# A change to a kernel

A Trainium2 kernel in raw Bass. Each change is traced through the code before it is run; then its result is given, and at the end why.

## The inputs

From the reference program:

~~~python
D_MODEL = 1024
BATCH = 1
SEQ = 1024
DEPTH = 2
CTX_LEN = 256
GRID_W = 64
D_BRANCH = D_MODEL // 2
N_EVEN = (DEPTH + 1) // 2
N_ODD = DEPTH // 2
POOL_WINDOWS = (2, 4, 8, 16)
POOL_GROUP = D_BRANCH // len(POOL_WINDOWS)
SHORT_CONV_W = 3
RWKV_HEAD = 64
RWKV_HEADS = D_BRANCH // RWKV_HEAD
D_DECAY_LORA = 32
D_AAA_LORA = 32
D_GATE_LORA = 96
CONF_CONV_W = 31
EVEN_IN = 6 * D_BRANCH
ODD_IN = 8 * D_BRANCH
NORM_EPS = 1e-6
LNX_EPS = 64e-5
CONF_LN_EPS = 1e-5
_first_inputs = first_inputs
_narrow_inputs = first_inputs
DEPTH_2 = 1
N_ATT_HEADS = 8
ATT_HEAD_DIM = 64
ATT_WIDTH = N_ATT_HEADS * ATT_HEAD_DIM
KV_LATENT = 128
IDX_HEADS = 4
IDX_DIM = 64
TOPK_MAX = 256
Q_BLOCK = 128
N_MLP_GROUPS = 8
MLP_GROUP_DIM = 64
MLP_WIDTH = N_MLP_GROUPS * MLP_GROUP_DIM
CHUNK = 128
MIX_WIDTH = ATT_WIDTH + MLP_WIDTH
D_FF = 2816
DEEPNORM_ALPHA = float((2 * DEPTH_2) ** 0.25)
DEEPNORM_BETA = float((8 * DEPTH_2) ** -0.25)
LN_EPS = 1e-5
_first_inputs_2 = second_inputs
def setup_inputs(seed=0):
    out = dict(first_inputs(seed))
    for name, value in second_inputs(seed + 1).items():
        if name != "x":
            out[name + "_2"] = value
    return out
def setup_inputs(seed=0):
    import zlib
    import numpy as np
    out = dict(_drawn_inputs(seed))
    spreads = {}
    factors = {'kv_norm_g_2': 2.745}
    for name, (base, spread) in spreads.items():
        noise = np.random.default_rng([zlib.crc32(name.encode()), seed]).standard_normal(out[name].shape)
        drawn = base * np.exp(spread * noise) if base else spread * noise
        out[name] = __import__('jax').numpy.asarray(drawn.astype(out[name].dtype))
    for name, factor in factors.items():
        out[name] = (out[name] * factor).astype(out[name].dtype)
    return out
~~~

## The kernel

This version passes the check below. Parts that the changes do not touch are left out, as marked.

~~~python
from contextlib import ExitStack, contextmanager
import itertools
import concourse.bass as bass
import numpy as np
from concourse import mybir
P = 128
D = 1024
KD = D // P
SEQ = 1024
CTX = 256
T = SEQ + CTX
DB = 512
JB = DB // P
# ... lines 14 to 27 left out
HALF = 64
# ... lines 29 to 42 left out
        self.base = 0
class Link:
# ... lines 45 to 51 left out
    def fori(self, n, per):
        self.sem.base += self.here
        self.here = 0
        with self.eng.Fori(0, n) as i:
            self.loop = i * per
            yield i
# ... lines 58 to 63 left out
def program(nc, A):
# ... lines 65 to 79 left out
    S_R, S_K, S_V, S_KK, S_LD0, S_A0, S_LD1, S_A1 = range(8)
    with root:
# ... lines 82 to 131 left out
        class Totals:
            def __init__(self, ctx, name, chunks, squares, groups, acc=None):
                self.chunks, self.squares, self.groups = chunks, squares, groups
                width = max(self.span(gi)[1] for gi in range(len(groups)))
                self.acc = sb(ctx, f"{name}_totals", [P, chunks[-1][0] + chunks[-1][1]]) if acc is None else acc
# ... lines 137 to 218 left out
        def in_turn(n_tiles, prepare, finish, primed=False, following=None):
            if not primed:
                for m in range(2):
                    prepare(m)
            yield
            for m in range(n_tiles):
                if m + 2 < n_tiles:
                    prepare(m + 2)
                finish(m)
                if m + 2 >= n_tiles and following:
                    prepare(m + 2)
                yield
# ... lines 231 to 236 left out
        class Cut:
            def __init__(self, src, parts, kt, chunks):
                self.src, self.parts, self.kt, self.chunks = src, parts, kt, chunks
            def count(self, c, k):
                return c * self.kt + k + 1
            def on_sp(self, sp):
                pass
            def on_pe(self, pe):
                pass
            def on_pool(self, pool):
                pass
            def lead_act(self, act):
                pass
            def lead_dve(self, dve):
                pass
            def await_rows(self, act, c, k):
                pass
# ... lines 254 to 259 left out
            def on_dve(self, dve, cs):
                for c in cs:
                    t, w = self.chunks[c]
                    for k in range(self.kt):
                        dve.wait_ge(high_ready.h, high_ready.base + self.count(c, k))
# ... lines 265 to 269 left out
        class LoadedCut(Cut):
            PIECES = ((0, 2, 0, 512), (2, 4, 0, 512), (4, 8, 0, 512), (0, 4, 512, T), (4, 8, 512, T))
            def on_sp(self, sp):
                for n, (k, end, t, stop) in enumerate(self.PIECES):
# ... lines 274 to 284 left out
        class Norm(Cut):
            def __init__(self, std, name, chunks, eps, centre, gain, bias, in_place, early):
# ... lines 287 to 289 left out
                self.early, self.t_buf, self.ahead = early, None, {}
            def at(self, q):
                return q.base + self.ahead.get(q, 0)
# ... lines 293 to 402 left out
            def on_act(self, act):
                for c, (t, w) in enumerate(self.chunks):
# ... lines 405 to 407 left out
                    for k in range(KD):
                        act.wait_ge(scaled.h, self.at(scaled) + self.count(c, k))
                        high = self.parts.high[:, k, t:t + w]
                        if self.bias is None:
# ... lines 412 to 418 left out
            def low(self, dve, c, k):
                t, w = self.chunks[c]
                dve.wait_ge(high_ready.h, high_ready.base + self.count(c, k))
                low, high = self.parts.low[:, k, t:t + w], self.parts.high[:, k, t:t + w]
                if self.bias is None:
# ... lines 424 to 443 left out
            def early_act(self, act, i, total):
# ... lines 445 to 449 left out
                elif i == 9:
# ... lines 451 to 464 left out
            def on_pool(self, pool):
                if not self.in_place or self.bias is None:
                    return
                for c, (t, w) in enumerate(self.chunks):
                    for k in range(KD):
                        pool.wait_ge(parts_ready.h, parts_ready.base + self.count(c, k))
                        x = xT[:, k, t:t + w]
                        nc.gpsimd.tensor_scalar(x, x, self.bias(k, c), None, ALU.add).then_inc(pool_step.h, 1)
            def await_bias(self, dve, k):
                if self.in_place and self.bias is not None:
                    dve.wait_ge(pool_step.h, pool_step.base + self.count(len(self.chunks) - 1, k))
            def end(self):
# ... lines 477 to 480 left out
                if self.in_place and self.bias is not None:
                    pool_step.base += n * KD
        def combine_stage(name, ring, w_dram, rhs, chunks, groups, update, squares, norm, primed, following, cut=Cut):
            items = [(gi, m) for gi in range(len(groups)) for m in range(KD)]
            n_items = len(items)
            with ExitStack() as ctx:
# ... lines 487 to 490 left out
                with nc.Block(name) as block:
# ... lines 492 to 500 left out
                    def _(act):
# ... lines 502 to 508 left out
                        next(steps)
# ... lines 510 to 515 left out
                    def _(dve):
# ... lines 517 to 530 left out
                        next(steps)
# ... lines 532 to 537 left out
                    def _(pe):
# ... lines 539 to 543 left out
                        for i, (gi, m) in enumerate(items):
# ... lines 545 to 547 left out
                            for c in groups[gi]:
                                t, w = chunks[c]
                                def ready(k):
                                    pe.wait_ge(parts_ready.h, parts_ready.base + head.count(c, k))
# ... lines 552 to 569 left out
        def deepnorm_update(m, t, w, at, alpha=ALPHA):
            x = xT[:, m, t:t + w]
            return nc.vector.scalar_tensor_tensor(x, x, alpha, PS[:, at:at + w], ALU.mult, ALU.add)
        def in_e_stage(ring, parts, head, following):
# ... lines 574 to 598 left out
            with ExitStack() as ctx:
# ... lines 600 to 611 left out
                with nc.Block("in_e") as block:
# ... lines 613 to 639 left out
                    def _(pe):
                        def product(m, c):
# ... lines 642 to 647 left out
                            def ready(k):
                                pe.wait_ge(parts_ready.h, parts_ready.base + head.count(c, k))
# ... lines 650 to 677 left out
                    def _(act):
                        def finish(m):
# ... lines 680 to 687 left out
                            elif q == VB:
# ... lines 689 to 691 left out
                            elif q == GB:
                                act.wait_ge(ya_ready.h, ya_ready.base + 3 * i + 3)
                                act.dma_start(y_out[i], ya).then_inc(ya_stored.h, 16)
                            elif q == ZB:
# ... lines 696 to 699 left out
                        next(steps)
# ... lines 701 to 709 left out
                    def _(dve):
# ... lines 711 to 720 left out
                        def finish(m):
# ... lines 722 to 752 left out
                            elif q == GC:
# ... lines 754 to 767 left out
                            elif q == GB:
# ... lines 769 to 771 left out
                            elif q == ZB:
# ... lines 773 to 785 left out
                        next(steps)
# ... lines 787 to 820 left out
        def mix_stage():
            NH = 2 * JB
            COPIES = 64 + NH
            with ExitStack() as ctx:
# ... lines 825 to 861 left out
                LOUT = (S_LD0, S_LD1, S_A0, S_A1)
                with nc.Block("mix") as block:
# ... lines 864 to 1028 left out
                    def _(pe):
                        def low_rank(j):
                            pe.wait_ge(M["mixed"], 3 * j + 3)
                            for c, (t, w) in enumerate(PAD_CHUNKS):
                                for n in range(2):
                                    lo = HALF * n
                                    last = nc.tensor.matmul(PS[lo:lo + HALF, t:t + w], low1[:, j, lo:lo + HALF],
# ... lines 1036 to 1108 left out
                                if i % 6 == 3:
                                    gate(j, 1)
                                    bonus_sums(j - 1)
                            spread(j)
                        bonus_sums(JB - 1)
            loaded.base += 32
            for q in u_in:
                q.base += 16
            for q in gz_in:
                q.base += 32
            for q in gz_stored + bon_stored:
                q.base += 16 * (JB // 2)
            for q in (bon_part, bon_made, bon_summed, bon_ready):
                q.base += JB
        def scan_stage():
# ... lines 1124 to 1131 stand in the diff
            T_DONE = 2 * 2 + 2 * 4 * (LEVELS - 1)
            X_DONE = 2 * 2 + 2 * 4 * (LEVELS - 2)
            XT_DONE = 2 * 4 * LEVELS
            M_STRICT, M_INCL, M_PAIR_T, M_EYE, M_QUAD, M_LEVELS = range(6)
            T_V, T_A, T_B, T_K = range(4)
            halves = [slice(0, HALF), slice(HALF, P)]
            with ExitStack() as ctx:
                tin = sb(ctx, "scan_tin", [P, 12, JB, P])
                AR = sb(ctx, "AR", [P, 2, 2, JB, NC, 2, HALF])
                Bc = sb(ctx, "Bc", [P, JB, NC, 2, HALF])
                Kc = sb(ctx, "Kc", [P, JB, NC, 2, HALF])
                Vc = sb(ctx, "Vc", [P, JB, NC, 2, HALF])
                cum = sb(ctx, "cum", [P, 2, JB, P])
                cex = sb(ctx, "cex", [P, 2, JB, P])
                E1 = sb(ctx, "E1", [P, 2, JB, P])
# ... lines 1147 to 1164 left out
                names = ("cum_ready", "exp_ready", "prepared", "v_ready", "transposed", "tok_ready", "products", "masked",
# ... lines 1166 to 1169 left out
                scan_stored, scan_in_sem = stored[0], slot_in[0]
                reset_in = slot_in[1]
                ld_in, akk_in, rkv_in = landed[0:2], landed[2], landed[3]
                kab = v("k_a", 0, 4).unsqueeze(2).to_broadcast([P, JB, P])
                units = [(j, h, d) for j in range(JB) for h in range(2) for d in range(2)]
                def own_half(c, d):
                    return c if d == 0 else 1 - c
                def tokens(c, d):
                    return halves[own_half(c, d)]
                def two_banks(b, w=512):
                    return PS[:, b * 512:(b + 2) * 512].rearrange("p (b n) -> p b n", b=2)[:, :, 0:w]
                def unit_at(j, h):
                    return h * JB + j
                def all_turns(body):
                    for g in range(LAST + 1):
                        body(g, g % 2, None if g < CTX_TURNS else g - CTX_TURNS)
                with nc.Block("scan") as block:
                    @block.sync
                    def _(sp):
# ... lines 1189 to 1208 stand in the diff
                        sp.dma_start(masks[:, :, :], A["masks"]).then_inc(loaded.h, 16)
                        load_first(5, S_A0, 1, fwd, akk_in)
                        load_first(3, S_KK, 1, fwd, akk_in)
                        load_first(11, S_A1, 1, bwd, akk_in)
                        load_first(9, S_KK, 1, bwd, akk_in)
                        load_first(0, S_R, 3, fwd, rkv_in)
                        load_first(6, S_R, 3, bwd, rkv_in)
                        sp.wait_ge(S["transposed"], 2)
                        load_turn(CTX_AT + P, CTX_AT)
                        for n in range(MAIN_TURNS):
                            turn = CTX_TURNS + n - 1
                            sp.wait_ge(S["transposed"], 8 * turn + 2)
                            load_turn(n * P, SEQ - P - n * P, 8 * turn + 2, turn * PRODUCTS)
                    @block.vector
# ... lines 1223 to 1237 stand in the diff
                                at0, at1 = plog[:, p, 0, d], plog[:, p, 1, d]
                                wide = lambda x: x.unsqueeze(3).to_broadcast([P, JB, NC, HALF])
                                link(nc.vector.tensor_tensor_scan(
                                    c.rearrange("p j t -> p (j t)"), reset[:, :, :].rearrange("p j t -> p (j t)"),
                                    decay.rearrange("p j t -> p (j t)"), 0.0, ALU.mult, ALU.add))
                                yield
# ... lines 1244 to 1249 stand in the diff
                                    link(nc.vector.tensor_copy(at1, q4(ce)[:, :, :, 32:33].squeeze(3)))
                                    link(nc.vector.tensor_tensor(at0, q4(c)[:, :, :, 63:64].squeeze(3), at1,
                                                                 ALU.subtract))
                                    yield
                                    link(nc.vector.tensor_tensor(q4(c), wide(at1), q4(ce), ALU.subtract))
                                f_in = fold[:, p, :, d]
                                first, second = d, 1 - d
                                link(nc.vector.tensor_tensor(f_in[:, 0], plog[:, 1 - p, 1, d, :, second],
                                                             at0[:, :, first], ALU.add))
# ... lines 1259 to 1265 stand in the diff
                                f = lambda q: tin[:, 6 * d + q]
                                part = Kc[:, :].rearrange("p j c d t -> p (j c d t)")[:, d * 512:d * 512 + 512]\
                                    .rearrange("p (j t) -> p j t", j=JB)
                                link(nc.vector.scalar_tensor_tensor(part, f(aa), -1.0, kab, ALU.add, ALU.mult))
                                nc.vector.tensor_tensor(f(aa), f(kk), f(aa), ALU.mult)
                                yield
                                if g == 0:
                                    dve.wait_ge(rkv_in.h, rkv_in.base + 32)
                                link(nc.vector.scalar_tensor_tensor(f(k_), part, 1.0, f(k_), ALU.add, ALU.mult))
                                yield
                            for d in range(2):
                                dve.wait_ge(S["exp_ready"], g * 2 + (d + 1))
                                for c in ((slice(0, NC),), (1, 0))[d]:
                                    q = c if d == 0 else 1 - c
                                    f = lambda x: x.rearrange("p j (q t) -> p j q t", q=NC)[:, :, q]
                                    nc.vector.tensor_tensor(Kc[:, :, c, d], f(tin[:, 6 * d + k_]), f(cum[:, d]),
                                                            ALU.mult)
                                    nc.vector.tensor_tensor(Bc[:, :, c, d], f(tin[:, 6 * d + aa]), f(cum[:, d]),
                                                            ALU.mult)
                                    yield
                                    nc.vector.scalar_tensor_tensor(AR[:, p, 0, :, c, d], f(tin[:, 6 * d + kk]), -1.0,
                                                                   f(E1[:, d]), ALU.mult, ALU.mult)
                                    last = nc.vector.tensor_tensor(AR[:, p, 1, :, c, d], f(tin[:, 6 * d + r]),
# ... lines 1289 to 1299 stand in the diff
                            def decayed(dst, c, b):
                                strict_incl = masks[:, M_STRICT:M_INCL + 1].rearrange("p q t -> p (q t)")
                                return nc.vector.copy_predicated(
                                    dst[:, c], strict_incl.unsqueeze(1).to_broadcast([P, 2 * JB, P]).bitcast(mybir.dt.int32),
                                    PS[:, b * 512:(b + 2) * 512].rearrange("p (u t) -> p u t", t=P))
                            def pairs_turned(c, b):
                                src = PS[:, b * 512:(b + 2) * 512].rearrange("p (u t) -> p u t", t=HALF)
                                return nc.vector.copy_predicated(
                                    XT0[:, c], masks[:, M_PAIR_T].unsqueeze(1).to_broadcast([P, 2 * JB, HALF])
                                    .bitcast(mybir.dt.int32), src[:, 0::2])
                            def pairs(c):
                                return nc.vector.transpose(X0[:, c].rearrange("p u t -> p (u t)"),
                                                           XT0[:, c].rearrange("p u t -> p (u t)"))
                            for c in range(NC):
                                dve.wait_ge(S["products"], g * PRODUCTS + 4 * (c + 1))
                                decayed(LMB, c, 4 * c)
# ... lines 1316 to 1318 left out
                            for lv in range(1, LEVELS + 1):
                                for c in range(NC):
                                    dve.wait_ge(S["t_done"], g * T_DONE + (2 + 2 * c if lv == 1 else
                                                                           4 + 8 * (lv - 2) + 4 * c + 4))
                                    if lv == 1:
                                        m = masks[:, M_QUAD].unsqueeze(1).to_broadcast([P, 2 * JB, HALF])
                                        ins = nc.vector.tensor_tensor(
                                            TT[:, c], bank(2 + 2 * c).rearrange("p (u t) -> p u t", t=HALF), m,
                                            ALU.mult)
                                    else:
                                        at = M_LEVELS + 2 * (lv - 2)
                                        m = masks[:, at:at + 2].unsqueeze(2).to_broadcast([P, 2, JB, HALF])
                                        by_head = lambda x: x.rearrange("p h (j t) -> p h j t", j=JB)
                                        ins = nc.vector.tensor_tensor(
                                            TT[:, c].rearrange("p (h j) t -> p h j t", h=2),
                                            by_head(two_banks(2 + 2 * c, 256)), m, ALU.mult)
                                    ins.then_inc(S["t_ready"], 1)
# ... lines 1336 to 1341 stand in the diff
                                pass
                            for c in range(NC):
                                dve.wait_ge(S["uv_ready"], g * NC + (c + 1))
                                dve.wait_ge(S["sa_done"], g * (4 * NC) + (4 * c + 4))
                                nc.vector.tensor_tensor(SA[:, c].rearrange("p (h u) t -> p h (u t)", h=2),
                                                        two_banks(0, 256),
                                                        UV[:, c].rearrange("p (h u) t -> p h (u t)", h=2),
# ... lines 1349 to 1354 stand in the diff
                                                             st.rearrange("p d j v -> p d (j v)"), two_banks(2, 256),
                                                             ALU.add))
# ... lines 1357 to 1362 stand in the diff
                    def _(act):
                        link = Link(act, act_step)
                        def exponentials(g, p, d):
                            act.wait_ge(S["cum_ready"], g * 2 + (d + 1))
                            link(nc.scalar.activation(E1[:, d], cex[:, d], ACT.Exp, scale=-EXP_HALF))
                            yield
                            link(nc.scalar.activation(cex[:, d], cum[:, d], ACT.Exp, scale=-EXP_HALF))
                            yield
                            nc.scalar.activation(cum[:, d], cum[:, d], ACT.Exp, scale=EXP_HALF)
                            yield
                            nc.scalar.activation(fold[:, p, :, d], fold[:, p, :, d], ACT.Exp, scale=-EXP_HALF)\
                                .then_inc(S["exp_ready"], 1)
                        def copy_turned(g, p, lo, hi):
                            for n in range(lo, hi):
                                act.wait_ge(S["transposed"], g * 8 + (n + 1))
                                nc.scalar.activation(tok[:, p, n // 2, n % 2].rearrange("p j k -> p (j k)"), bank(6 + n % 2),
# ... lines 1379 to 1388 left out
                        for d in range(2):
                            for _ in exponentials(0, 0, d):
                                pass
# ... lines 1392 to 1394 left out
                        def body(g, p, out):
                            last = g == LAST
                            exps = [iter(()) if last else exponentials(g + 1, 1 - p, d) for d in range(2)]
# ... lines 1398 to 1401 left out
                            def keep_turned(lo, hi):
                                if not last:
                                    copy_turned(g + 1, 1 - p, lo, hi)
                            for lv in range(1, LEVELS + 1):
                                for c in range(NC):
                                    by_head = lambda x: x[:, c].rearrange("p (h j) t -> p h (j t)", h=2)
                                    xt_n = g * XT_DONE + (8 * (lv - 1) + 4 * c + 4)
                                    if lv == 1:
                                        move(flat(X, c), bank(2 + 2 * c), "x_done", g * X_DONE + (2 + 2 * c), "x_ready")
                                        act.wait_ge(S["xt_done"], xt_n)
                                        nc.scalar.activation(by_head(XT)[:, 0], bank(6 + c, 256), ACT.Copy)
                                        nc.scalar.activation(by_head(XT)[:, 1], bank(3 + 2 * c, 256), ACT.Copy)\
                                            .then_inc(S["xt_ready"], 1)
                                    elif lv < LEVELS:
                                        move(by_head(X), two_banks(2 + 2 * c, 256), "x_done",
                                             g * X_DONE + (4 + 8 * (lv - 2) + 4 * c + 4), "x_ready")
                                        move(flat(XT, c), bank(6 + c), "xt_done", xt_n, "xt_ready")
                                    else:
                                        move(by_head(XT), two_banks(2 + 2 * c, 256), "xt_done", xt_n, "xt_ready")
                                    if lv == 2:
                                        move(flat(AKV, c), bank(c), "akv_done", g * (2 * NC) + (2 * c + 2), "akv_ready")
                                    if lv in (3, 4):
                                        for _ in range(2):
                                            next(exps[lv - 3], None)
                                for e in exps[0:max(lv - 2, 0)]:
                                    for _ in e:
                                        pass
                            for c in range(NC):
                                move(WT[:, c].rearrange("p d j t -> p d (j t)"), two_banks(2 + 2 * c, 256), "wt_done",
                                     g * (4 * NC) + (4 * c + 4), "wt_ready")
                                move(flat(UV, c), bank(6 + c), "uv_done", g * (2 * NC) + (2 * c + 2), "uv_ready")
                            if out:
                                act.wait_ge(scan_stored.h, out * 32 + scan_stored.base)
                            for c in range(NC):
                                keep_turned(4 * c, 4 * c + 2)
                                if out is not None:
                                    act.wait_ge(S["o_done"], out * (4 * NC) + (4 * c + 4))
                                    for d in range(2):
                                        nc.scalar.activation(osb[:, d, :, tokens(c, d)],
                                                             bank(4 + d, 256, c * 256).rearrange("p (j t) -> p j t", j=JB),
                                                             ACT.Copy).then_inc(o_ready.h, 1)
                                keep_turned(4 * c + 2, 4 * c + 4)
                            if out is None:
# ... lines 1445 to 1453 left out
                    def _(pool):
                        def join_values(g):
                            if g:
                                pool.wait_ge(scan_in_sem.h, g * LOADS + scan_in_sem.base)
# ... lines 1458 to 1466 left out
                        def body(g, p, out):
                            if g != LAST:
# ... lines 1469 to 1471 left out
                    def _(pe):
                        def turn_over(g, p, lo, hi):
                            if lo == 0:
# ... lines 1475 to 1477 left out
                            for n in range(lo, hi):
# ... lines 1479 to 1487 left out
                        def body(g, p, out):
                            last_turn = g == LAST
# ... lines 1490 to 1504 left out
                            def spread(place, src, lhsT, rhs_, done):
                                for j, h, d in units:
                                    u, at = unit_at(j, h), halves[src(h, d)]
                                    b, n, to = place(h, d)
                                    ins = nc.tensor.matmul(bank(b, HALF, (n + j) * HALF)[halves[to]], lhsT[at, u],
# ... lines 1510 to 1514 left out
                            def t_products(lv, c):
                                if lv == 1:
# ... lines 1517 to 1519 left out
                                if lv == 2:
                                    pe.wait_ge(S["xt_ready"], g * (2 * LEVELS) + (c + 1))
                                pe.wait_ge(S["x_ready"], g * (2 * (LEVELS - 1)) + (2 * (lv - 2) + c + 1))
                                spread(lambda h, d: (2 + 2 * c + h, 0, d ^ h), same, LMB[:, c, :, 0:HALF], X[:, c], "t_done")
                            def x_products(lv, c):
                                if lv == 1:
# ... lines 1526 to 1528 left out
                                else:
                                    pe.wait_ge(S["xt_ready"], g * (2 * LEVELS) + (2 * (lv - 2) + c + 1))
                                pe.wait_ge(S["t_ready"], g * (2 * LEVELS) + (2 * (lv - 1) + c + 1))
                                if lv == 1:
# ... lines 1533 to 1535 left out
                                elif lv < LEVELS:
# ... lines 1537 to 1540 left out
                            decayed_products(0, Bc, 0, "products")
                            if out is not None:
                                pe.wait_ge(o_ready.h, o_ready.base + out * 4)
                            decayed_products(1, Bc, 4, "products")
                            pe.wait_ge(S["masked"], g * MASKED + 1)
                            decayed_products(0, Kc, 0, "products")
# ... lines 1547 to 1552 left out
                            decayed_products(1, Kc, 0, "products")
                            x_products(1, 1)
                            for lv in range(2, LEVELS + 1):
                                for c in range(NC):
                                    t_products(lv, c)
                                if lv == 2:
# ... lines 1559 to 1563 left out
                                for c in range(NC):
                                    x_products(lv, c)
# ... lines 1566 to 1579 left out
                            for c in range(NC):
# ... lines 1581 to 1595 left out
                                if out is not None:
# ... lines 1597 to 1611 left out
                                pe.wait_ge(S["sa_ready"], g * NC + (c + 1))
                                if not end:
                                    across(2, lambda j, h, d: tok[halves[d], p, T_B, c, j, halves[h]],
                                           lambda j, h, d: SA[halves[d], c, unit_at(j, h)], "u_done", True, start=False)
                                if out is not None:
                                    pe.wait_ge(S["r_done"], out * (2 * NC) + (2 * c + 2))
                                    across(o_bank, lambda j, h, d: tok[halves[d], p, T_V, c, j, halves[h]],
                                           lambda j, h, d: LMK[halves[d], c, unit_at(j, h), HALF:P], None, False,
                                           start=False, stop=False, at=c * 256)
                                    across(o_bank, lambda j, h, d: SA[halves[d], c, unit_at(j, h)],
                                           lambda j, h, d: LMB[halves[d], c, unit_at(j, h), HALF:P], "o_done", True,
                                           start=False, at=c * 256)
                                if not last_turn:
                                    turn_over(g + 1, 1 - p, 4 * c + 2, 4 * c + 4)
                        all_turns(body)
# ... lines 1627 to 1633 stand in the diff
            pool_step.base += 4
            stored[0].base += 32 * MAIN_TURNS
            o_ready.base += 4 * MAIN_TURNS
        def rwkv_out_stage(yT, ring, following):
            OF, OB, BON, GZ = range(4)
            NH = 2 * JB
            turns = [(c, j) for c in range(2) for j in range(JB)]
            row_in, side_in = landed, slot_in
            rows_added, rows_centred, rows_kept, heads_summed = norm_done, mean_done, sq_done, sum_done
            heads_spread, rows_scaled = cen_done, y_ready
            with ExitStack() as ctx:
                tin = sb(ctx, "ro_tin", [P, JB, 4, SEQ])
                o = sb(ctx, "ro_o", [P, JB, SEQ])
                sq = sb(ctx, "ro_sq", [P, 2, SEQ])
                rstd = sb(ctx, "ro_rstd", [NH, SEQ])
# ... lines 1649 to 1758 left out
        def in_o_stage(ring, parts, head):
# ... lines 1760 to 1777 left out
            with ExitStack() as ctx:
# ... lines 1779 to 1786 left out
                with nc.Block("in_o") as block:
# ... lines 1788 to 1797 left out
                    def _(pe):
                        def product(m, c):
# ... lines 1800 to 1805 left out
                            def ready(k):
                                pe.wait_ge(parts_ready.h, parts_ready.base + head.count(c, k))
# ... lines 1808 to 1831 left out
                    def _(act):
                        def finish(m):
# ... lines 1834 to 1871 left out
                            elif kind == "silu":
# ... lines 1873 to 1875 left out
                        next(steps)
# ... lines 1877 to 1899 left out
                    def _(dve):
                        def taps():
                            for j in range(JB):
                                nc.vector.tensor_scalar(cv[:, j, :], h[:, j, :], v("conf_dw_w", 4 * HALF_TAPS + j),
                                                        v("conf_dw_b", j), ALU.mult, ALU.add).then_inc(conv_done.h, 1)
                                yield
                                done = 1
                                for tap in range(TAPS):
# ... lines 1908 to 1917 left out
                                    yield
# ... lines 1919 to 1928 left out
                        def finish(m):
# ... lines 1930 to 1939 left out
                            elif kind == "out":
# ... lines 1941 to 1947 left out
                        next(steps)
                        head.on_dve(dve)
                        taken = 0
                        for m, _ in enumerate(steps):
                            ready = TAPS * (min(m + 1, 2 * JB) // 2)
                            for _ in range(min(TAPS_A_TILE, ready - taken)):
                                next(conv)
# ... lines 1955 to 1994 left out
        def ffn_stage(name, ring, w_up, w_down, head, norm, is_last, following):
# ... lines 1996 to 2013 left out
            biased_in = head.bias is not None
# ... lines 2015 to 2040 left out
            with ExitStack() as ctx:
# ... lines 2042 to 2051 left out
                norm.ahead = head.counts()
# ... lines 2053 to 2063 left out
                def await_slot(eng, q, w):
# ... lines 2065 to 2068 left out
                    elif j >= 7:
                        eng.wait_ge(prod.h, prod.base + 4 + (j - 7) // 2 + 1)
                    elif j >= 3:
# ... lines 2072 to 2080 left out
                def row(part, o, i):
                    return (hh if part is xh else hl)[:, i] if o is None else part[:, o, i]
# ... lines 2083 to 2112 left out
                with nc.Block(name) as block:
                    @block.sync
                    def _(sp):
# ... lines 2116 to 2141 left out
                        if is_last:
                            for c, (t, w) in enumerate(MAIN_CHUNKS):
                                for k in range(1, KD, 2):
                                    sp.wait_ge(biased_rows.h, biased_rows.base + (KD if biased_in else 0) + norm.count(c, k))
# ... lines 2146 to 2168 left out
                    def _(pe):
# ... lines 2170 to 2185 left out
                        def product(q, i):
# ... lines 2187 to 2193 left out
                            elif i < 4 and q == N_PLAIN:
# ... lines 2195 to 2241 left out
                        for i in range(2 * KD):
# ... lines 2243 to 2247 left out
                            elif i >= 3:
# ... lines 2249 to 2260 left out
                    def _(act):
                        def x_part(o, i, n):
                            high, bias = row(xh, o, i), row_bias(o, i)
                            if bias is None:
# ... lines 2265 to 2294 left out
                        for k in range(KD):
                            act.wait_ge(scaled.h, head.at(scaled) + head.count(0, k))
# ... lines 2297 to 2303 left out
                        for k in range(KD):
                            act.wait_ge(scaled.h, head.at(scaled) + head.count(1, k))
# ... lines 2306 to 2359 left out
                        def biased(c):
                            t, w = MAIN_CHUNKS[c]
                            for k in range(KD):
                                act.wait_ge(scaled.h, norm.at(scaled) + norm.count(c, k))
# ... lines 2364 to 2379 left out
                    def _(dve):
                        def x_rest(o, i, n):
                            dve.wait_ge(x_high.h, x_high.base + n + 1)
                            high, low, bias = row(xh, o, i), row(xl, o, i), row_bias(o, i)
                            if bias is None:
# ... lines 2385 to 2459 left out
                        dve.wait_ge(scaled.h, head.at(scaled) + head.count(1, KD - 1))
# ... lines 2461 to 2481 left out
                        for q in QUADS:
                            m = 0
                            for i in range(7):
# ... lines 2485 to 2491 left out
                                elif i == 3:
# ... lines 2493 to 2497 left out
                                elif i == 4:
# ... lines 2499 to 2502 left out
                                elif i == 5:
# ... lines 2504 to 2507 left out
                                elif i == 6:
# ... lines 2509 to 2546 left out
                norm.ahead = {}
# ... lines 2548 to 2562 left out
        def mixer_stage(mT, ring, head, following):
            NQ, NH = SEQ // P, 8
# ... lines 2565 to 2590 left out
            with ExitStack() as mixer:
# ... lines 2592 to 2635 left out
                def take(steps, us):
                    while us > 0:
                        cost = next(steps, None)
                        if cost is None:
                            return
                        us -= cost
                with ExitStack() as ctx:
# ... lines 2643 to 2665 left out
                    with nc.Block("in_2") as block:
# ... lines 2667 to 2688 left out
                        def _(pe):
                            def product(m, c):
# ... lines 2691 to 2696 left out
                                def ready(k):
                                    pe.wait_ge(parts_ready.h, parts_ready.base + head.count(c, k))
# ... lines 2699 to 2701 left out
                            def unit(u):
# ... lines 2703 to 2705 left out
                                elif u == 3:
# ... lines 2707 to 2711 left out
                            def sums(banks, x, count, ready, need, done):
                                for c, (t, w) in enumerate(MAIN_CHUNKS):
                                    pe.wait_ge(ready, need(c))
                                    for j in range(count):
                                        last = nc.tensor.matmul(bank(banks[c]), avg[:, :], x(j, t, w), start=j == 0,
                                                                stop=j == count - 1)
# ... lines 2718 to 2775 left out
                        def _(act):
# ... lines 2777 to 2807 left out
                            next(steps)
# ... lines 2809 to 2841 left out
                        def _(dve):
# ... lines 2843 to 2869 left out
                            next(steps)
# ... lines 2871 to 2967 left out
                def steps_of(n):
                    for k in range(0, n // NH + 1, 4):
                        yield place["head", n, k], k, min(4, n // NH + 1 - k)
                with nc.Block("attention") as block:
# ... lines 2972 to 3065 left out
                    def _(act):
# ... lines 3067 to 3073 left out
                        def turned(n):
# ... lines 3075 to 3077 left out
                            for k0 in range(0, n // NH + 1, 4):
                                t, count = place["head", n, k0], min(4, n // NH + 1 - k0)
                                act.wait_ge(S["a_transposed"], t + 1)
                                nc.scalar.activation(pT[:, p % 2, k0:k0 + count, n % 2, :],
                                                     bank(4 + t % 2, count * P).rearrange("p (k t) -> p k t", k=count),
# ... lines 3083 to 3120 left out
                    def _(dve):
# ... lines 3122 to 3124 left out
                        def select(b):
# ... lines 3126 to 3129 left out
                            if b in SIGNED:
# ... lines 3131 to 3133 left out
                                yield 0.6 + 1.04e-3 * w
                                link(nc.vector.tensor_scalar(e, x, thr, 3.0e38, ALU.is_le, ALU.mult))
                                yield 0.1 + 0.67e-3 * w
# ... lines 3137 to 3144 left out
                                yield 0.9 + 1.04e-3 * w
# ... lines 3146 to 3148 left out
                            yield 0.6 + 1.04e-3 * w
                            link(nc.vector.tensor_scalar(e, x, thr, None, ALU.is_equal))
                            yield 0.1 + 0.67e-3 * w
                            link(nc.vector.tensor_tensor_scan(o, one_row[:, 0:w], e, 0.0, ALU.mult, ALU.add))
                            yield 0.2 + 2.1e-3 * w
                            link(nc.vector.scalar_tensor_tensor(o, o, spare[:, 1:2], e, ALU.is_gt, ALU.mult))
                            yield 0.25 + 1.04e-3 * w
                            link(nc.vector.scalar_tensor_tensor(x, x, thr, o, ALU.is_lt, ALU.max))
                            yield 0.25 + 1.04e-3 * w
                            link(nc.vector.tensor_scalar(x, x, -NEG, None, ALU.mult))
                            selected.add(b)
                            yield 0.1 + 0.67e-3 * w
                        fill = itertools.chain(*[select(b) for b in groups[0]])
# ... lines 3162 to 3187 left out
                        take(fill, 13.0)
                        dve.wait_ge(S["a_loaded"], 32)
                        for s in range(STEPS + 1):
                            b = s // 4
                            if s < PAIRS:
                                while b >= 2 and b not in selected:
                                    if b >= 5:
                                        finish_round()
                                    next(fill if b < 5 else late)
                                for n in (2 * s, 2 * s + 1):
                                    add(n)
                                    if n < len(ROUNDS_AT):
                                        take(fill, 0.4 * (b + 1))
# ... lines 3201 to 3204 left out
                                    else:
                                        finish_round()
                                        take(itertools.chain(fill, late), 0.65 * (b + 1))
# ... lines 3208 to 3219 left out
        def setup_stage(ring, norm, first_tiles):
            LOADS_AT = (0, 2, 6, 11, 16)
            N_FIRST = LOADS_AT[-1]
            with ExitStack() as ctx:
# ... lines 3224 to 3229 left out
                with nc.Block("setup") as block:
                    @block.sync
                    def _(sp):
                        sp.dma_start(cs[:, :, :], A["c_rows"].to_broadcast([P, 2, D])).then_inc(loaded.h, 16)
                        for n, (lo, hi) in enumerate(zip(LOADS_AT, LOADS_AT[1:])):
                            sp.dma_start(ada[:, lo:hi], A["ada"][lo:hi].rearrange("n p k -> p n k")).then_inc(landed[n].h, 16)
# ... lines 3236 to 3331 left out
def constants():
    i = np.arange(P)
    same_head = (i[:, None] // 64 == i[None, :] // 64)
    before = (i[:, None] < i[None, :])
# ... lines 3336 to 3340 left out
    for at in (0, 32, 64):
# ... lines 3342 to 3347 left out
    lower = [((row >> lv) % 2 == 1) & ((col >> lv) == (row >> lv) - 1) for lv in range(N_LEVELS)]
# ... lines 3349 to 3353 left out
    for w in POOL_WINDOWS:
        for length in (LINE, CTX):
            t = np.arange(length)
            lo, hi = np.clip(t - w // 2, 0, length), np.clip(t - w // 2 + w, 0, length)
            counts.append(1.0 / (hi - lo))
# ... lines 3359 to 3365 left out
def kernel(**inputs):
    import concourse.bacc as bacc
    from concourse.bass_utils import run_bass_kernel_spmd
    g = {k: np.asarray(a) for k, a in inputs.items()}
    def tiles(w, order=None):
        k, n = w.shape
        t = w.reshape(k // P, P, n // P, P).transpose(2, 1, 0, 3)
        return t if order is None else t[order]
# ... lines 3374 to 3413 left out
~~~

## The check

Each version is built for the chip and then run in the instruction-level simulator with its race detector on. The run must end, and the outputs must be finite and agree with the reference within bounds. A version can fail by a data race, a semaphore race, a deadlock, NaN or inf, wrong values, a read of memory that it has not written, or a refusal by the build. The simulator fills memory that was never written with NaN and refuses most reads of bytes that still belong to an earlier tile.

## Change 1, to the kernel above

~~~diff
--- before.py
+++ after.py
@@ -1124,8 +1124,8 @@
             NC = P // HALF
             MASKED = 6
             PRODUCTS = 16
-            LOADS = 16 * 8
-            PIECE_AT = (2, 6, 10, 12)
+            LOADS = 16 * 6
+            PIECE_AT = (2, 6, 10)
             CTX_TURNS, MAIN_TURNS = CTX // P, SEQ // P
             LAST = CTX_TURNS + MAIN_TURNS - 1
             LEVELS = N_LEVELS - 1
@@ -1189,20 +1189,19 @@
                         sp.dma_start(reset[:, :, :], A["reset"]).then_inc(reset_in.h, 16)
                         flat_in = scan_in[:].rearrange("a j p t -> p (a j) t")
                         to = tin[:, :].rearrange("p f j t -> p (f j) t")
-                        PIECES = ((2, 1, 2, 0), (8, 1, 2, 1), (0, 2, 0, 0), (3, 1, 3, 0), (4, 2, 4, 0), (6, 2, 0, 1),
-                                  (9, 1, 3, 1), (10, 2, 6, 1))
-                        def load_turn(fwd, bwd, transposed=None, products=None):
-                            for n, (lo, count, at, d) in enumerate(PIECES):
-                                if n and transposed and n < 4:
-                                    sp.wait_ge(S["transposed"], transposed + 2 * n)
-                                elif n and products is not None:
-                                    sp.wait_ge(S["products"], products + PIECE_AT[n - 4])
-                                t = (fwd, bwd)[d]
-                                sp.dma_start(to[:, lo * JB:(lo + count) * JB, :],
-                                             flat_in[:, at * JB:(at + count) * JB, t:t + P]).then_inc(scan_in_sem.h, 16)
                         def load_first(lo, at, n, t, q):
                             sp.dma_start(to[:, lo * JB:(lo + n) * JB, :], flat_in[:, at * JB:(at + n) * JB, t:t + P])\
                                 .then_inc(q.h, 16)
+                        PIECES = ((2, 2, 2, 0), (8, 2, 2, 1), (5, 1, 5, 0), (0, 2, 0, 0), (6, 2, 0, 1), (11, 1, 7, 1))
+                        def load_turn(fwd, bwd, transposed=None, products=None):
+                            for d, (lo, at, t) in enumerate(((4, S_LD0, fwd), (10, S_LD1, bwd))):
+                                load_first(lo, at, 1, t, ld_in[d])
+                            for n, (lo, count, at, d) in enumerate(PIECES):
+                                if transposed and n < 3:
+                                    sp.wait_ge(S["transposed"], transposed + 2 * n + 2)
+                                elif products is not None:
+                                    sp.wait_ge(S["products"], products + PIECE_AT[n - 3])
+                                load_first(lo, at, count, (fwd, bwd)[d], scan_in_sem)
                         fwd, bwd = CTX_AT, CTX_AT + P
                         load_first(4, S_LD0, 1, fwd, ld_in[0])
                         load_first(10, S_LD1, 1, bwd, ld_in[1])
@@ -1223,15 +1222,12 @@
                     def _(dve):
                         link = Link(dve, dve_step)
                         r, k_, vv, kk, ld, aa = range(6)
-                        def prepare(g, p):
-                            if g:
-                                dve.wait_ge(scan_in_sem.h, g * LOADS + scan_in_sem.base)
-                            else:
+                        def decays(g, p, ds):
+                            if g == 0:
                                 dve.wait_ge(reset_in.h, reset_in.base + 16)
                                 dve.wait_ge(pool_step.h, pool_step.base + 1)
-                            for d in range(2):
-                                if g == 0:
-                                    dve.wait_ge(ld_in[d].h, ld_in[d].base + 16)
+                            for d in ds:
+                                dve.wait_ge(ld_in[d].h, ld_in[d].base + 16 * (g + 1))
                                 c, ce = cum[:, d], cex[:, d]
                                 decay = tin[:, 6 * d + ld]
                                 q4 = lambda x: x.rearrange("p j (q t) -> p j q t", q=NC)
@@ -1244,6 +1240,7 @@
                                 if d == 0:
                                     link(nc.vector.tensor_copy(at0, q4(c)[:, :, :, 31:32].squeeze(3)))
                                     link(nc.vector.tensor_tensor(q4(c), q4(c), wide(at0), ALU.subtract))
+                                    yield
                                     link(nc.vector.tensor_copy(at1, q4(c)[:, :, :, 63:64].squeeze(3)))
                                 else:
                                     link(nc.vector.tensor_tensor(ce, c, decay, ALU.subtract))
@@ -1259,7 +1256,10 @@
                                 link(nc.vector.tensor_tensor(f_in[:, 1], at1[:, :, first], at0[:, :, second], ALU.add))
                                 nc.vector.tensor_tensor(ce, c, decay, ALU.subtract).then_inc(S["cum_ready"], 1)
                                 yield
-                            if g == 0:
+                        def operands(g, p):
+                            if g:
+                                dve.wait_ge(scan_in_sem.h, g * LOADS + scan_in_sem.base)
+                            else:
                                 dve.wait_ge(pool_step.h, pool_step.base + 4)
                                 dve.wait_ge(akk_in.h, akk_in.base + 64)
                             for d in range(2):
@@ -1289,11 +1289,15 @@
                                                                    f(cex[:, d]), ALU.mult)
                                 last.then_inc(S["prepared"], 1)
                                 yield
+                        def prepare(g, p):
+                            yield from decays(g, p, (1,) if g > 1 else (0, 1))
+                            yield from operands(g, p)
                         for _ in prepare(0, 0):
                             pass
                         def body(g, p, out):
                             last = g == LAST
                             steps = iter(()) if last else prepare(g + 1, 1 - p)
+                            ahead = decays(g + 2, p, (0,)) if g + 2 <= LAST else iter(())
                             def fill(n):
                                 for _ in range(n):
                                     next(steps, None)
@@ -1336,6 +1340,8 @@
                                     if lv == 1:
                                         dve.wait_ge(S["products"], g * PRODUCTS + 4 * (NC + c + 1))
                                         decayed(LMK, c, 0).then_inc(S["masked"], 1)
+                                        if c == NC - 1 and g:
+                                            fill(2)
                                     else:
                                         fill(2)
                             for _ in steps:
@@ -1349,6 +1355,9 @@
                                                         ALU.add).then_inc(S["sa_ready"], 1)
                                 if last and c == NC - 1:
                                     return
+                                if c == NC - 1:
+                                    next(ahead, None)
+                                    next(ahead, None)
                                 dve.wait_ge(S["u_done"], g * (4 * NC) + (4 * c + 4))
                                 st = ST[:, :, :, :]
                                 link(nc.vector.tensor_tensor(st.rearrange("p d j v -> p d (j v)"),
@@ -1357,6 +1366,8 @@
                                 factor = fold[:, p, 1] if c == 0 else fold[:, 1 - p, 0]
                                 nc.vector.tensor_tensor(st, st, factor.unsqueeze(3).to_broadcast([P, 2, JB, HALF]),
                                                         ALU.mult).then_inc(S["st_ready"], 1)
+                            for _ in ahead:
+                                pass
                         all_turns(body)
                         link.end()
                     @block.scalar
@@ -1627,7 +1638,7 @@
             loaded.base += 16
             reset_in.base += 16
             for q in ld_in:
-                q.base += 16
+                q.base += 16 * (LAST + 1)
             akk_in.base += 64
             rkv_in.base += 32
             slot_in[0].base += LOADS * LAST
~~~

### Trace

1. The hunks in order.
 - Constants: `LOADS` goes from 128 to 96 and `PIECE_AT` to three entries.
 - SP: the `ld` slots 4 and 10 of `tin` move to `ld_in[0/1]`, and the other ten slots become six pieces on `scan_in_sem`.
 - DVE `prepare` splits into `decays(g, p, ds)`, which writes `cum`, `cex`, `plog`, `fold`, and `operands(g, p)`, which writes `tin`, `Kc`, `Bc`, `AR`.
 - The `d == 0` branch gains a `yield`.
 - New `prepare` skips d = 0 for g > 1. New `ahead` is `decays(g + 2, p, (0,))`.
 - A `fill(2)` is added at lv 1, c = 1 when g > 0.
 - `ahead` is stepped at c = 1 of the state loop and drained after it.
 - `ld_in` bases advance by `16 * (LAST + 1)`.

2. Piece coordinates. The source order is R0 K1 V2 KK3 LD0=4 A0=5 LD1=6 A1=7. `(2,2,2,0)` fills slots 2,3 with V,KK; `(8,2,2,1)` fills 8,9; `(5,1,5,0)` takes A0; `(0,2,0,0)` and `(6,2,0,1)` take R,K; `(11,1,7,1)` takes A1. With slots 4 and 10 all twelve are covered, and the arguments match `load_first(lo, at, n, t, q)`.

3. Semaphore totals. Six pieces of 16 make 96 = `LOADS`. LAST = 2 + 8 - 1 = 9. `load_turn` runs 1 + 8 = 9 times, so `LOADS * LAST` holds. Each `ld_in` gets 1 + 9 = 10 increments of 16, equal to `16 * (LAST + 1)`. The wait `16 * (g + 1)` has one DMA outstanding at a time, provided that the load of turn g+1 follows the read of turn g.

4. Are the `ld` slots overwritten too early? They load at `transposed` ≥ 8·turn+2. The unchanged call for turn 1 already loads every slot after only `transposed` ≥ 2, so that count had to stand after all of `prepare(0)`. The waits in `turn_over` for `lo == 0` are left out. On DVE, decays of a turn precede its operands, so their reads come first in queue order. No failure is visible from the printed lines.

5. Does `ahead` overwrite live data? In body g it writes `cum[:, 0]`, `cex[:, 0]`, `plog[:, p, :, 0]`, `fold[:, p, :, 0]`. `for _ in steps: pass` has already finished `operands(g+1)`, which read `cum`, `cex`, `E1`. `fold[:, p, 1]` is read by DVE at c = 0, ahead of `ahead` at c = 1; the c = 1 factor is `fold[:, 1 - p, 0]`, the other parity. `plog[:, 1 - p, 1, 0]`, of turn g+1, has been written by then. `cum_ready` still counts d0, d1 per turn.

6. Can `ahead` block? It needs `ld_in[0]` at 16(g+3), which SP issues after `transposed` ≥ 8(g+1)+2. SP first needs `products` g·16+10, already past in body g. Transposes 0 and 1 of turn g+1 come from body g's PE, though the line calling them is left out. With `keep_turned(0, 2)` at c = 0 on ACT, nothing printed makes them depend on u_done of c = 1.

7. Now the generator's schedule, since `steps` became shorter and gained an early fill. Which `next` first waits on `exp_ready`? In the old code, d0 had 2 yields (after the scan, at the end) and d1 had 3; the first part of operands has 2 per direction, 4 in all. Thus next 10 met `dve.wait_ge(S["exp_ready"], g * 2 + (d + 1))`. Fills came as two per (lv, c) from lv 2: lv2 c0 1–2, c1 3–4, lv3 c0 5–6, c1 7–8, lv4 c0 9–10. The wait fell in lv 4.

8. When does ACT supply that `exp_ready`? `exponentials` has four instructions, the last of which increments. At lv 3, after each c's moves, ACT takes two: `E1` and `cex` after c = 0, `cum` and `fold` after c = 1. So d0 arrives after the lv 3, c = 1 moves. The old wait at lv 4 was behind this.

9. New code, body 0: turn 1 runs `decays` with (0, 1), now 3 + 3 = 6 yields, then 4; the wait is at next 11. There is no lv 1 fill because `g` is 0. Fills: lv2 1–4, lv3 5–8, lv4 c0 9–10, c1 11–12. The wait again lies in lv 4, and the d1 wait at next 14 lies in lv 5 c0 (or the drain), after ACT's lv 4. Body 0 goes through.

10. New code, body 1: turn 2 runs `decays(2, p, (1,))`, 3 yields, then operands' 4, so next 8 waits on `exp_ready` ≥ 5. Fills: lv1 c1 takes 1–2, lv2 c0 3–4, lv2 c1 5–6, lv3 c0 7–8. The wait is reached in the second step at lv 3, c = 0. At that moment DVE has issued five `t_ready` increments in this body: two each for lv 1 and lv 2, and one for lv 3 c0.

11. Can ACT reach the fifth `exp_ready` without more from DVE? At lv 3 c0 it runs its moves, `E1`, `cex`. At lv 3 c1 it first does `move(by_head(X), ..., "x_done", g * X_DONE + (4 + 8 * (lv - 2) + 4 * c + 4), "x_ready")`, offset 20, whereas c = 0 ends at 16. Those increments come from PE's `x_products(3, 1)`, which waits `t_ready` ≥ g·2·LEVELS + 2·2+1+1, the sixth of the body. DVE issues the sixth only after leaving the blocked `fill(2)`. If lv 3 were `LEVELS`, the corresponding `xt_done` move would depend on the same `x_products`.

12. Could something else break the cycle? `exponentials` for d0 has its `cum_ready` early through `ahead`, but ACT's program order is unchanged, and the trailing drain `for e in exps[0:max(lv - 2, 0)]` comes after the c loop of lv 3. Lines 1398–1401 and 1316–1318 are left out. A fill hidden in the latter would only advance the DVE wait. The Trainium skill describes ScalarE and VectorE queues as strict FIFO, so ACT's later exponentials cannot pass its blocked move.

13. The cycle is DVE (exp_ready) → ACT (x_done) → PE (t_ready) → DVE, in body 1, on every schedule. The data orders in steps 4 and 5 raise no earlier certain fault. The forecast is a hang at level 3 of the second turn.

Verdict before the run: it deadlocks (chance of passing: 4 in 100).

### Result

The version deadlocked.

~~~text
DeadlockException: Deadlock detected!
simulate(): machine quiescent with 72 timeline(s) still parked — deadlock:
  core 0 I-10723: parked on SemWait { wait: SyncWait { sync_type: semaphore, id: 192, ant_name: Some("t_ready"), wait_mode: sem_ge_imm, wait_value: Some(16), wait_reg: None }, receive_overhead_ns: 29 }
  core 0 I-7432: parked on SemWait { wait: SyncWait { sync_type: semaphore, id: 187, ant_name: Some("transposed"), wait_mode: sem_ge_imm, wait_value: Some(18), wait_reg: None }, receive_overhead_ns: 0 }
  core 0 I-7767: parked on SemWait { wait: SyncWait { sync_type: semaphore, id: 184, ant_name: Some("exp_ready"), wait_mode: sem_ge_imm, wait_value: Some(5), wait_reg: None }, receive_overhead_ns: 7 }
[cut]
~~~

## Trying a fix

Steps 10 to 13 found it: DVE's `exp_ready` 5 faces PE's `t_ready` 16, the sixth of body 1 with LEVELS 5; the message is cut. Both directions' exponentials must come a level earlier on ACT; dropping `fill(2)` alone leaves the d = 1 wait at lv 4, c = 0.

~~~diff
--- before.py
+++ after.py
@@ -1432,8 +1432,8 @@
                                     if lv == 2:
                                         move(flat(AKV, c), bank(c), "akv_done", g * (2 * NC) + (2 * c + 2), "akv_ready")
-                                    if lv in (3, 4):
+                                    if lv in (2, 3):
                                         for _ in range(2):
-                                            next(exps[lv - 3], None)
-                                for e in exps[0:max(lv - 2, 0)]:
+                                            next(exps[lv - 2], None)
+                                for e in exps[0:lv - 1]:
                                     for _ in e:
                                         pass
~~~

From body 1 on, the d = 0 wait at lv 3, c = 0 needs only ACT's lv 2, and the d = 1 wait at lv 3, c = 1 follows the sixth `t_ready`. In body 0, ACT's `cum_ready` waits are met by DVE's fills at lv 2, c = 1 and lv 3, c = 0, neither needing ACT's later moves. Instruction and semaphore totals stay. The left-out waits in `turn_over` and an early overwrite of `tin` that the hang hid remain the main risks. Chance of passing: 77 in 100.

The patched version passed the check.

The pass confirms that the hang is cured with both `fill(2)` and `ahead` kept; no wait is added, and the patched version was not run on a chip. The three changed places, the `lv in (2, 3)` test, the index `exps[lv - 2]` and the drain's range, were tested only together. What is given up is slack in body 0: ACT meets `cum_ready` for d = 0 at lv 2, c = 0, before DVE's next fill supplies it. The forecast's risk in `turn_over` rested on left-out lines.

## Why change 1 failed

A wait inside a filler step may be reached only when the other engines can supply its increment from what this engine has already issued. The rule comes from the code's waits; the Trainium skill's page on hangs lists unsatisfiable semaphore waits, and its TensorE page gives ACT and DVE strict FIFO queues. Before the change, nine yields and no lv 1 fill put the d = 0 wait at next 10 and the d = 1 wait at next 12, both in lv 4. A chip would hang too (not run).

The trace in hindsight. The forecast was right, by the real cause. Steps 10 and 11 decided it, and the message fixes `LEVELS` = 5, so step 11's case "If lv 3 were `LEVELS`" does not arise. One count in step 9 is false: in body 0 the d = 0 wait is met at next 11 and two yields follow it, so the d = 1 wait is met at next 13, not next 14. Next 13 still falls in lv 5 c0, so the step's conclusion stands.

The trace counted only the first wait of body 1. The d = 1 wait is met two steps later, at next 10, and a repair has to serve it as well.

Steps 4, 6 and 12 leaned partly on left-out lines (`turn_over` waits, its calls, 1316–1318 and 1398–1401). The stop in body 1 shows that body 0 and its `ahead` ran through, as steps 6 and 9 expected. The patched version's pass, with the loads and `ahead` unchanged, leaves steps 4 and 5 without a checker failure; it settles nothing about the chip.

To carry over. When a generator of filler work loses yields or gains an earlier step, recount which `next` meets each semaphore wait, the later ones included, and check that the other engine can reach the increment using only what this engine has already issued at that point.
